# A change to a kernel

A Trainium2 kernel in raw Bass. Each change is traced through the code before it is run; then its result is given, and at the end why.

## The inputs

From the reference program:

~~~python
D_MODEL = 1024
BATCH = 1
SEQ = 512
DEPTH = 1
DEC_BATCH = 8
DEC_SEQ = 8
PAST_LEN = 2048
PAGE_SIZE = 128
NORM_EPS = 1e-6
SSM_D_INNER = 2 * D_MODEL
SSM_HEAD_DIM = 64
SSM_N_HEADS = SSM_D_INNER // SSM_HEAD_DIM
SSM_N_GROUPS = 8
SSM_D_STATE = 128
SSM_CONV_WIDTH = 4
SSM_CONV_DIM = SSM_D_INNER + 2 * SSM_N_GROUPS * SSM_D_STATE
SSM_BC_WIDTH = SSM_N_GROUPS * SSM_D_STATE
SSM_CHUNK = 128
ATTN_HEAD_DIM = 64
ATTN_N_HEADS = D_MODEL // ATTN_HEAD_DIM
ATTN_N_KV_HEADS = 4
ATTN_Q_PER_KV = ATTN_N_HEADS // ATTN_N_KV_HEADS
ATTN_Q_WIDTH = ATTN_N_HEADS * ATTN_HEAD_DIM
ATTN_KV_WIDTH = ATTN_N_KV_HEADS * ATTN_HEAD_DIM
WINDOW = 128
ROPE_THETA = 10000.0
PEER_N_KEYS = 128
PEER_N_EXPERTS = PEER_N_KEYS * PEER_N_KEYS
PEER_HEADS = 8
PEER_QUERY_DIM = 128
PEER_HALF_DIM = PEER_QUERY_DIM // 2
PEER_TOPK = 16
PEER_BLOCK = 128
IN_SPLIT_SIZES = (SSM_D_INNER, SSM_CONV_DIM, SSM_N_HEADS, ATTN_Q_WIDTH, ATTN_KV_WIDTH, ATTN_KV_WIDTH, D_MODEL, D_MODEL)
~~~

The reference program's inputs, by name, type and shape:

~~~text
x_prompt: float32 [1, 512, 1024]
x_sample: float32 [8, 8, 1024]
state_conv: float32 [1, 8, 3, 4096]
state_ssm: float32 [1, 8, 32, 64, 128]
cache_k_window: float32 [1, 8, 128, 4, 64]
cache_v_window: float32 [1, 8, 128, 4, 64]
norm_mix_w: float32 [1, 1024]
w_in: float32 [1, 1024, 9760]
conv_w: float32 [1, 4, 4096]
conv_b: float32 [1, 4096]
dt_bias: float32 [1, 32]
a_log: float32 [1, 32]
d_skip: float32 [1, 32]
ssm_norm_w: float32 [1, 2048]
w_ssm_out: float32 [1, 2048, 1024]
attn_sinks: float32 [1, 16]
w_attn_out: float32 [1, 1024, 1024]
w_out: float32 [1, 1024, 1024]
norm_ffn_w: float32 [1, 1024]
peer_w_q: float32 [1, 1024, 1024]
peer_sub_keys: float32 [1, 2, 128, 64]
peer_u: float32 [1, 16384, 1024]
peer_v: float32 [1, 16384, 1024]
norm_final_w: float32 [1024]
~~~

## The kernel

This version passes the check below. Parts that the changes do not touch are left out, as marked.

~~~python
from contextlib import ExitStack
import concourse.bass as bass
from concourse import mybir
import numpy as np
F32 = mybir.dt.float32
F32R = mybir.dt.float32r
U32 = mybir.dt.uint32
ALU = mybir.AluOpType
ACT = mybir.ActivationFunctionType
AX = mybir.AxisListType
P = 128
D = 1024
KD = D // P
SEQ = 512
SB, SL = 8, 8
NS = SB * SL
T = SEQ + NS
HT = T // 2
CHUNKS = SEQ // P
NC = CHUNKS + 1
INNER = 2 * D
CI = INNER // P
NH, HP, NG = 32, 64, 8
# ... lines 24 to 27 left out
UA = UNITS + SB // 2
GA_AT = UA - 2 * KD
PU = CHUNKS * NG
SU = NC * NG
# ... lines 32 to 39 left out
N_DT = 0
N_XBC = 1
N_Z = N_XBC + CX
N_QKV = N_Z + CI
N_GA = N_QKV + 12
N_ATT = N_GA + KD
N_SSM = N_ATT + KD
# ... lines 47 to 66 left out
P_DT, P_XBC, P_QKV = N_DT, N_XBC, N_Z
P_ATT = P_QKV + 12
P_SSM = P_ATT + KD
P_OUT = P_SSM + 2 * KD
P_PQ = P_OUT + KD
P_SHIFT = N_PQ - P_PQ
# ... lines 73 to 77 left out
class Idx:
    def __init__(self, base, i=0, stride=0):
        self.b, self.i, self.s = base, i, stride
        self.par = base % 2
        if isinstance(i, int):
            base, i, stride = base + i * stride, 0, 0
        self.v = base + i * stride if stride else base
        self.half = base // 2 + i * (stride // 2) if stride else base // 2
        self.first = not stride and base < 2
        self.quart = (self.b - N_V) // 4 + i * (stride // 4)
def plus(n, k):
    return Idx(n.b + k, n.i, n.s)
def slot_of(n):
    return n.b % 2 if n.b < N_V else (2, 3, 1, 0)[(n.b - N_V) % 4]
# ... lines 92 to 110 left out
def at(t, i):
    if isinstance(i, int):
# ... lines 113 to 116 left out
def chunk(c):
    return (c * P, P) if not isinstance(c, int) or c < CHUNKS else (SEQ, NS)
def tokens_of(c):
    return (c * P, P) if c < CHUNKS else (DT, P)
def dram(t, i):
    if isinstance(i, int):
        return t[i]
    return t[bass.ds(i, 1)].rearrange("a p c -> (a p) c")
def dram3(t, i):
    if isinstance(i, int):
        return t[:, i]
    return t[:, bass.ds(i, 1)].rearrange("p a i t -> (p a) i t")
def build(nc, xT, wt, pu, pv, consts, params, subk, conv_in, ropes, amask, smask, s_in, kct, kc, vc,
# ... lines 130 to 136 left out
    with ctx:
# ... lines 138 to 161 left out
        whi = [put(split_r, f"whi{i}", [P, KD, P], F32R) for i in range(2)]
        wlo = [put(split_r, f"wlo{i}", [P, KD, P], F32R) for i in range(2)]
        HH = put(h_r, "h_hi", [P, KD, T], F32R)
        HL = put(h_r, "h_lo", [P, KD, T], F32R)
# ... lines 166 to 217 left out
        S = put(s_r, "state", [P, INNER])
# ... lines 219 to 251 left out
        SC = [put(a_r, f"scores{i}", [P, 4, 2 * WIN]) for i in range(2)]
        AM4 = [put(a_r, f"att_small{i}", [P, 6, 4]) for i in range(2)]
        z_r = over(r2)
        ATT = put(z_r, "att", [P, KD, T])
# ... lines 256 to 292 left out
        whi += [put(e_r, f"whi{i}", [P, KD, P], F32R) for i in (2, 3)]
        wlo += [put(e_r, f"wlo{i}", [P, KD, P], F32R) for i in (2, 3)]
# ... lines 295 to 302 left out
        PS = [ctx.enter_context(nc.psum_tensor(f"ps{i}", [P, 512], F32)) for i in range(8)]
# ... lines 304 to 331 left out
        hi_done, split_ready, tile_done = sem("hi_done"), sem("split_ready"), sem("tile_done")
        slot_used = [sem(f"slot_used{i}") for i in range(2)]
# ... lines 334 to 336 left out
        dve_own = sem("dve_own")
# ... lines 338 to 345 left out
        y_ready, y_used, sd_ready, s_ready = [sem(n) for n in ("y_ready", "y_used", "sd_ready", "s_ready")]
        bms_ready, ubs_ready, off_ready, s0d_ready, cs_ready, cs_used = [
            sem(n) for n in ("bms_ready", "ubs_ready", "off_ready", "s0d_ready", "cs_ready", "cs_used")]
# ... lines 349 to 360 left out
        ga_half, ga_used, sig_ready = [sem(n) for n in ("ga_half", "ga_used", "sig_ready")]
# ... lines 362 to 373 left out
        def _(sp):
            def load(n, src):
                if not n.first:
                    sp.wait_ge(split_ready, n.v - 1)
                sp.dma_start(raw[n.par][:, :], src).then_inc(raw_in[n.par], 16)
# ... lines 379 to 381 left out
            with sp.Fori(1, ahead) as i:
# ... lines 383 to 421 left out
            for v in range(2 * NG):
# ... lines 423 to 425 left out
                sp.wait_ge(cs_used, 2 * v + 2)
# ... lines 427 to 435 left out
            load(Idx(N_QKV + 4), dram(wt, N_QKV + 4))
            load(Idx(N_QKV + 5), dram(wt, N_QKV + 5))
            load(Idx(N_QKV + 6), dram(wt, N_QKV + 6))
            with sp.Fori((N_QKV + 5) // 2 + 1, (N_GA + 3) // 2) as i:
# ... lines 440 to 455 left out
            with sp.Fori((N_GA + 5) // 2, N_V // 2) as i:
# ... lines 457 to 460 left out
            def load_v(n, v):
                sp.dma_start(raw[slot_of(n)][:, :], dram(v_tiles, v)).then_inc(v_in[slot_of(n)], 16)
# ... lines 463 to 467 left out
            for j in range(2, 4):
                sp.wait_ge(split_ready, N_V + j - 3)
                load_v(Idx(N_V + j), j)
            with sp.Fori(1, ET // 4) as i:
                for j in range(4):
                    n = Idx(N_V + j, i, 4)
                    sp.wait_ge(split_ready, n.v - 3)
                    load_v(n, i * 4 + j)
        @block.gpsimd
        def _(pool):
            def low(n):
                slot = slot_of(n)
                pool.wait_ge(hi_done, n.v + 1)
                hi = whi[slot][:, :, :].rearrange("p k c -> p (k c)")
                lo = wlo[slot][:, :, :].rearrange("p k c -> p (k c)")
                pool.tensor_tensor(lo, raw[n.par][:, :], hi.bitcast(F32), ALU.subtract).then_inc(split_ready, 1)
# ... lines 484 to 490 left out
            with pool.Fori(0, (N_Z + 1) // 2) as i:
# ... lines 492 to 527 left out
            low(Idx(N_QKV + 2))
            with pool.Fori((N_QKV + 3) // 2, N_GU // 2) as i:
# ... lines 530 to 547 left out
        def _(pe):
            def project(n, p, xh, xl, k0=0, first=True, last=True, norm=None, l0=0):
                slot = slot_of(n)
                pe.wait_ge(split_ready, n.v + 1)
                if first and not p.first:
                    pe.wait_ge(slot_used[p.par], p.half)
                for k in range(KD):
                    if norm is not None:
                        pe.wait_ge(h_ready, norm * KD + k + 1)
                    for w, x in ((whi, xh), (whi, xl), (wlo, xh)):
                        for h in range(2):
                            mm = pe.matmul(PS[2 * p.par + h][:, 0:HT], w[slot][:, k, :],
                                           x[:, k0 + k + (l0 if x is xl else 0), h * HT:(h + 1) * HT],
                                           start=first and k == 0 and w is whi and x is xh,
                                           stop=last and k == KD - 1 and w is wlo)
                mm.then_inc(tile_done, 1)
            def square_sum(count, buf, start=False, stop=False):
                pe.wait_ge(sq_ready, count + 1)
                for h in range(2):
                    mm = pe.matmul(PS[4 + h][:, 0:HT], ONES[:, :], SQ[buf][:, h * HT:(h + 1) * HT],
# ... lines 568 to 575 left out
            project(Idx(N_DT), Idx(P_DT), HH, HL, norm=0)
            for k in range(2):
                project(Idx(N_XBC + k), Idx(P_XBC + k), HH, HL)
            with pe.Fori(1, CX // 2 - 2) as i:
                for k in range(2):
                    project(Idx(N_XBC + k, i, 2), Idx(P_XBC + k, i, 2), HH, HL)
# ... lines 582 to 588 left out
            for k in range(2):
                project(Idx(N_Z - 4 + k), Idx(P_QKV - 4 + k), HH, HL)
# ... lines 591 to 601 left out
            for k in range(2):
                project(Idx(N_Z - 2 + k), Idx(P_QKV - 2 + k), HH, HL)
# ... lines 604 to 628 left out
            def scores_cb(u):
# ... lines 630 to 633 left out
                if u >= 3:
                    pe.wait_ge(y_used, u - 2)
# ... lines 636 to 659 left out
            def past_part(g, i):
                w, b = divmod(i, SB)
                v, lo = 2 * g + w, 256 + P * w + SL * b
                if i == 0:
                    pe.wait_ge(y_used, PU + g - 2)
# ... lines 665 to 670 left out
            def new_part(g, i):
# ... lines 672 to 676 left out
                if b == 0 and q >= 2:
                    pe.wait_ge(cs_used, q - 1)
# ... lines 679 to 682 left out
            def project_z(m, past=None, new=None):
                n = Idx(N_Z + m)
                slot = slot_of(n)
                pe.wait_ge(split_ready, n.v + 1)
                for h in range(2):
                    if m:
                        pe.wait_ge(zs_ready, 2 * m + h - 1)
                    for k in range(KD):
                        for i, (w, x) in enumerate(((whi, HH), (whi, HL), (wlo, HH))):
                            mm = pe.matmul(PS[2 + h][:, 0:HT], w[slot][:, k, :], x[:, k, h * HT:(h + 1) * HT],
                                           start=k == 0 and i == 0, stop=k == KD - 1 and i == 2)
                        if k == KD - 1:
                            mm.then_inc((z_half, tile_done)[h], 1)
                        if k % 4 == 3:
                            for j in range(8 * h + k - 3, 8 * h + k + 1):
                                if past is not None:
                                    past_part(past, j)
                                if new is not None:
# ... lines 701 to 705 left out
                for r in range(4):
                    h = 4 * g + r
                    out = bank(u)[64 * (r % 2):64 * (r % 2) + 64, P * (r // 2):P * (r // 2) + NS]
                    mm = pe.matmul(out, XDT[0:NS, h * HP:(h + 1) * HP], SEG[u % 2][0:NS, r, 0:NS],
                                   start=True, stop=True)
                mm.then_inc(y_ready, 1)
                if g < NG - 1:
                    project_z(2 * g + 1, past=g + 1)
                    scores_cb(u + 1)
                    project_z(2 * g + 2, new=g)
                else:
                    project_z(2 * g + 1, new=g)
            for k in range(2):
                p = Idx(P_QKV - 2 + k)
                pe.wait_ge(slot_used[p.par], p.half + 1)
            pe.wait_ge(silu_done, CI + 2)
            turn_x(0)
            turn_b(0)
            pe.wait_ge(acum_copied, 1)
            pe.wait_ge(silu_done, CX)
            scores_cb(0)
            turn_x(1)
            turn_b(1)
            for u in range(PU):
                unit(u)
            pe.wait_ge(mt_ready, PU + 1)
            project_z(0, past=0)
            for g in range(NG):
# ... lines 734 to 742 stand in the diff
            for k in (10, 11):
                p = Idx(P_QKV + k)
                pe.wait_ge(slot_used[p.par], p.half + 1)
            pe.wait_ge(rope_done, 10)
            for c in range(NC):
                t0, L = chunk(c)
                for k in range(2):
                    lo = (c % 2) * 2 * P + k * P
                    pe.transpose(PS[4 + c // 2][0:L, lo:lo + P], VT[k][:, t0:t0 + L], ident)
            for k in range(2):
                pe.transpose(PS[7][:, k * P:(k + 1) * P], KP[:, k, SEQ:SEQ + WIN], ident)
                mm = pe.transpose(PS[7][0:NS, (2 + k) * P:(3 + k) * P], KP[:, k, WIN + SEQ:WIN + T], ident)
            mm.then_inc(v_turned, 1)
            def scores_sample(u):
                pe.wait_ge(blk_staged, 1)
                pe.wait_ge(cache_in[u - UNITS], 64)
                for k in range(2):
                    b = 2 * (u - UNITS) + k
                    for g in range(AKV):
                        a, o = 64 * (g % 2), 32 * g
                        lhs = QS[a:a + 64, b, (g // 2) * 32:(g // 2) * 32 + 32]
                        ps = PS[2 * (u % 2) + k][o:o + 32, :]
                        pe.matmul(ps[:, 0:WIN], lhs, KCS[b][a:a + 64, g // 2, :], start=True, stop=True)
                        mm = pe.matmul(ps[:, WIN:WIN + NS], lhs, KP[a:a + 64, g // 2, WIN + SEQ:WIN + T],
                                       start=True, stop=True)
                mm.then_inc(sc_ready, 1)
            def scores(u):
                n, g = divmod(u, AKV)
                if u >= 2:
                    pe.wait_ge(sc_used, u - 1)
                if u >= UNITS:
                    scores_sample(u)
                    return
                a = 64 * (g % 2)
                for r in range(4):
                    lo = (r % 2) * 2 * WIN
                    mm = pe.matmul(PS[2 * (g % 2) + r // 2][:, lo:lo + 2 * WIN],
                                   QT[a:a + 64, (g // 2) * 4 + r, n * P:(n + 1) * P],
                                   KP[a:a + 64, g // 2, n * P:n * P + 2 * WIN], start=True, stop=True)
                mm.then_inc(sc_ready, 1)
# ... lines 783 to 793 left out
                    for r in range(4):
                        mm = pe.transpose(PS[4 + half][:, r * P:(r + 1) * P],
                                          SC[u % 2][:, r, half * WIN:(half + 1) * WIN], ident)
                mm.then_inc(pt_ready, 1)
            def values(u):
                n, g = divmod(u, AKV)
                pe.wait_ge(pt_copied, u + 1)
                if u >= UNITS:
                    v = u - UNITS
                    pe.wait_ge(o_done, UNITS // 2 + v)
                    for k in range(2):
                        for g in range(AKV):
                            a, o, q = 64 * (g % 2), 64 * k + 32 * (g // 2), P * k + 32 * g
                            out = PS[6][a:a + 64, o:o + 32]
                            pe.matmul(out, VCS[2 * v + k][:, g * DH:(g + 1) * DH], PT[:, 0, q:q + 32],
                                      start=True, stop=False)
                            mm = pe.matmul(out, VK[0:NS, NC, g * DH:(g + 1) * DH], PT[0:NS, 1, q:q + 32],
                                           start=False, stop=True)
                    mm.then_inc(pv_ready, 1)
                    return
                if u and g % 2 == 0:
                    pe.wait_ge(o_done, u // 2)
                a = 64 * (g % 2)
                for half in range(2):
                    mm = pe.matmul(PS[6][a:a + 64, :], VK[:, n + half, g * DH:(g + 1) * DH],
                                   PT[:, half, :], start=half == 0, stop=half == 1)
                mm.then_inc(pv_ready, 1)
            def gate_half(u):
                m, h = divmod(u - GA_AT, 2)
# ... lines 823 to 843 stand in the diff
            def group_sums(g, first=False):
                pe.wait_ge(zsq_ready, g * 2 + 2)
                if not first:
                    pe.wait_ge(zstd, g)
                for k in range(2):
                    for h in range(2):
                        mm = pe.matmul(PS[4 + h][:, 0:HT], ONES[:, :], SQZ[k][:, h * HT:(h + 1) * HT],
                                       start=k == 0, stop=k == 1)
                    mm.then_inc(zsq_used, 1)
            group_sums(0, first=True)
            pe.wait_ge(o_done, UNITS // 2 + SB // 2)
            for k in range(2):
                project(Idx(N_ATT + k), Idx(P_ATT + k), OH, OL)
                group_sums(k + 1)
            with pe.Fori(1, KD // 2 - 1) as i:
                for k in range(2):
                    project(Idx(N_ATT + k, i, 2), Idx(P_ATT + k, i, 2), OH, OL)
                    group_sums(i * 2 + (k + 1))
            for k in range(2):
                project(Idx(N_ATT + KD - 2 + k), Idx(P_ATT + KD - 2 + k), OH, OL)
                if k == 0:
                    group_sums(KD - 1)
            with pe.Fori(0, KD // 2) as i:
                for j in range(2):
                    n = [Idx(N_SSM + 3 * j + k, i, 6) for k in range(3)]
                    project(n[0], Idx(P_SSM + 2 * j, i, 4), HH, HL)
                    p = Idx(P_SSM + 2 * j + 1, i, 4)
                    if j == 0:
                        pe.wait_ge(yn_done, NG // 2)
                    project(n[1], p, YHA, YL, last=False)
                    if j == 0:
                        pe.wait_ge(yn_done, NG)
                    project(n[2], p, YHB, YL, first=False, l0=KD)
            pe.wait_ge(merged, KD)
            for k in range(2):
                project(Idx(N_OUT + k), Idx(P_OUT + k), MH, ML)
            square_sum(KD, 0, start=True)
            with pe.Fori(1, KD // 2) as i:
                for k in range(2):
                    project(Idx(N_OUT + k, i, 2), Idx(P_OUT + k, i, 2), MH, ML)
                    square_sum(i * 2 + (KD - 1 + k), 1 - k)
            square_sum(2 * KD - 1, 1, stop=True)
            def key_scores(h, k, p, first=False):
                pe.wait_ge(slot_used[p.par], p.half + 1)
# ... lines 888 to 897 left out
            def single(n):
                p, slot = plus(n, -P_SHIFT), slot_of(n)
                pe.wait_ge(split_ready, n.v + 1)
                pe.wait_ge(slot_used[p.par], p.half)
                for k in range(KD):
                    for w, x in ((whi, HH), (whi, HL), (wlo, HH)):
                        mm = pe.matmul(PS[2 * p.par][:, 0:DT], w[slot][:, k, :], x[:, k, 0:DT],
                                       start=k == 0 and w is whi and x is HH, stop=k == KD - 1 and w is wlo)
                mm.then_inc(tile_done, 1)
            def query(n, norm=None):
                project(n, plus(n, -P_SHIFT), HH, HL, norm=norm)
# ... lines 909 to 915 left out
            with pe.Fori(0, 2) as i:
                for j in range(2):
                    n = Idx(N_PQ + 5 + 3 * j, i, 6)
                    single(n)
                    single(plus(n, 1))
                    key_scores(i * 2 + (2 + j), j, plus(n, -1 - P_SHIFT))
                    query(plus(n, 2))
            for j in range(2):
                n = Idx(N_PQ + 17 + 3 * j)
                single(n)
                single(plus(n, 1))
                key_scores(6 + j, j, plus(n, -1 - P_SHIFT))
                if j == 0:
                    query(plus(n, 2))
# ... lines 930 to 943 left out
            for k in range(KD):
                for x in (HH, HL):
                    mm = pe.matmul(PS[4 + k // 4][:, k % 4 * P:(k % 4 + 1) * P],
                                   x[:, k, DT:T].bitcast(F32), ident, start=x is HH, stop=x is HL)
            mm.then_inc(hs_ready, 1)
            turn_parts(1, first=True)
            with pe.Fori(2, NC) as r:
# ... lines 951 to 965 left out
            def gate_turn(t, n, par, first=False):
                gates(t, first=first)
                for x in range(2 - par):
                    single(plus(n, x))
            for t in range(4):
                gate_turn(t, Idx(N_GU + (0, 2, 3, 5)[t]), t % 2, first=t == 0)
            with pe.Fori(0, BLOCKS // 2) as i:
# ... lines 973 to 975 left out
            with pe.Fori(0, LATE_U // 2) as i:
                for k in range(2):
                    single(Idx(N_LU + k, i, 2))
            def down(n, v, first=False):
                s = slot_of(n)
                b = (n.b - N_V) % 4
                pe.wait_ge(split_ready, n.v + 1)
                pe.wait_ge(act_ready, v + 1)
                order = (1, 3, 4, 5, 6, 7, 2, 0) if first else range(KD)
                for d in order:
                    if first and d in (0, 2):
                        p = Idx(N_V - 1 - P_SHIFT - (d == 2))
                        pe.wait_ge(slot_used[p.par], p.half + 1)
                    for w, x in ((whi, ACH), (whi, ACL), (wlo, ACH)):
                        mm = pe.matmul(PS[d][:, 0:DT], w[s][:, d, :], x[b][:, :],
                                       start=first and w is whi and x is ACH, stop=False)
                mm.then_inc(tile_done, 1)
            for j in range(4):
                down(Idx(N_V + j), j, first=j == 0)
            with pe.Fori(1, ET // 4 - 1) as i:
# ... lines 996 to 998 left out
            def last_block(d):
                for j in range(1, 4):
                    s = slot_of(Idx(N_ALL - 4 + j))
                    for w, x in ((whi, ACH), (whi, ACL), (wlo, ACH)):
                        mm = pe.matmul(PS[d][:, 0:DT], w[s][:, d, :], x[j][:, :], start=False,
                                       stop=j == 3 and w is wlo)
                mm.then_inc(sums_ready, 1)
            pe.wait_ge(split_ready, N_ALL)
# ... lines 1007 to 1025 left out
        def _(act):
            def halves(dst, p, func, **kw):
                for h in range(2):
                    ins = act.activation(dst[:, h * HT:(h + 1) * HT], PS[2 * p.par + h][:, 0:HT], func, **kw)
                return ins
            def norm(turn, src, before=None):
# ... lines 1032 to 1038 left out
                for h in range(2):
                    ins = act.activation(TMP[0][:, h * HT:(h + 1) * HT], PS[4 + h][:, 0:HT], ACT.Sqrt,
# ... lines 1041 to 1050 left out
            def high(n, lag=2):
                slot = slot_of(n)
                if lag:
                    act.wait_ge(tile_done, n.v - lag + 1)
                if n.b < N_V:
                    act.wait_ge(raw_in[n.par], n.half * 16 + 16)
                else:
                    act.wait_ge(v_in[slot], n.quart * 16 + 16)
                act.activation(whi[slot][:, :, :].rearrange("p k c -> p (k c)"), raw[slot][:, :], ACT.Copy)\
# ... lines 1060 to 1066 left out
            for h in range(2):
                ins = act.activation(DV[0:NH, h * HT:(h + 1) * HT], PS[h][0:NH, 0:HT], ACT.Identity,
                                     bias=Q[0:NH, Q_DTB:Q_DTB + 1])
            ins.then_inc(slot_used[0], 1)
# ... lines 1071 to 1073 left out
            def fill(n, m, k, first=False):
                high(plus(n, 2))
                if not first:
                    act.wait_ge(conv_done, m - 1)
                lo, hi = PS[2 * n.par], PS[2 * n.par + 1]
                act.activation(PB[k][:, 3:3 + HT], lo[:, 0:HT], ACT.Copy)
                act.activation(PB[k][:, 3 + HT:3 + SEQ], hi[:, 0:SEQ - HT], ACT.Copy)
                act.activation(SBF[k][:, :, 3:3 + SL],
                               hi[:, SEQ - HT:HT].rearrange("p (b j) -> p b j", b=SB), ACT.Copy)
                if not first:
                    act.wait_ge(silu_done, m - 1)
                for h in range(2):
                    ins = act.activation(CO[k][:, h * HT:(h + 1) * HT], (lo, hi)[h][:, 0:HT], ACT.Identity,
                                         bias=Q[:, bass.ds(m + Q_CB, 1)], scale=Q[:, bass.ds(m * 4 + (Q_CW + 3), 1)])
                ins.then_inc(slot_used[n.par], 1)
# ... lines 1089 to 1091 left out
            def conv_pair(i, tile0, fst, prev):
                for k in range(2):
                    n = Idx(N_XBC + k, i, 2)
                    fill(n, i * 2 + k, k, first=fst)
                    if k == 1 or prev is not None:
# ... lines 1097 to 1099 left out
            with act.Fori(1, CI // 2) as i:
                conv_pair(i, (UX, 0), False, (UX, 0))
            conv_pair(CI // 2, (UB, CI), False, (UX, 0))
            with act.Fori(CI // 2 + 1, CX // 2 - 1) as i:
# ... lines 1104 to 1106 left out
            act.activation(ACT_[:, 0:SEQ], PS[4][0:NH, :], ACT.Copy)
            act.activation(ACT_[:, SEQ:T], PS[5][0:NH, 0:NS], ACT.Copy).then_inc(acum_copied, 1)
# ... lines 1109 to 1141 left out
            def take_b(j):
# ... lines 1143 to 1147 left out
                act.activation(BTK[0:L, 2 * q:2 * q + 2, :],
                               PS[0 if c == CHUNKS else 3][0:L, 0:2 * P].rearrange("p (g n) -> p g n", g=2),
                               ACT.Copy).then_inc(b_taken, 1)
            def z_tile(m):
                if m >= 2:
                    act.wait_ge(yz_ready, m - 1)
                for h in range(2):
                    act.wait_ge((z_half, tile_done)[h], (m, N_Z + m)[h] + 1)
                    act.activation(TMP[m % 2][:, h * HT:(h + 1) * HT], PS[2 + h][:, 0:HT], ACT.Silu)\
# ... lines 1157 to 1162 left out
            for u in range(SU):
# ... lines 1164 to 1167 left out
                if u < SU - 1:
# ... lines 1169 to 1173 left out
                if u >= PU and u < SU - 1:
                    z_tile(2 * (u - PU) + 2)
            act.wait_ge(y_used, SU)
# ... lines 1177 to 1182 left out
            def swap(n, m, k, first=False):
                high(plus(n, 2))
                p = plus(n, P_QKV - N_QKV)
                if not first:
                    act.wait_ge(rope_done, m - 1)
                for h in range(2):
                    for q in range(4):
                        o = 32 * (q ^ 1)
                        ins = act.activation(RS[k][32 * q:32 * q + 32, h * HT:(h + 1) * HT],
                                             PS[2 * p.par + h][o:o + 32, 0:HT], ACT.Copy)
                ins.then_inc(rs_ready, 1)
            for k in range(2):
                swap(Idx(N_QKV + k), k, k, first=True)
            with act.Fori(1, 5) as i:
                for k in range(2):
                    swap(Idx(N_QKV + k, i, 2), i * 2 + k, k)
            for k in range(2):
                n = Idx(N_QKV + 10 + k)
                high(plus(n, 2))
                p = plus(n, P_QKV - N_QKV)
                halves(VT[k], p, ACT.Copy).then_inc(slot_used[p.par], 1)
            def weights(u):
                A = AM4[u % 2]
                act.wait_ge(m_ready, u + 1)
                if u >= UNITS:
                    for k in range(2):
                        act.activation(SC[u % 2][:, k, 0:WIN + NS], SC[u % 2][:, k, 0:WIN + NS], ACT.Exp,
                                       bias=A[:, 2, k:k + 1], scale=DH ** -0.5, accum_out=A[:, 4, k:k + 1])
                    act.activation(A[:, 5, 0:2], A[:, 3, 0:2], ACT.Exp).then_inc(p_exp, 1)
                    return
                for r in range(4):
                    act.activation(SC[u % 2][:, r, :], SC[u % 2][:, r, :], ACT.Exp, bias=A[:, 2, r:r + 1],
                                   scale=DH ** -0.5, accum_out=A[:, 4, r:r + 1])
                act.activation(A[:, 5, :], A[:, 3, :], ACT.Exp).then_inc(p_exp, 1)
            def take(u):
                act.wait_ge(pt_ready, u + 1)
                if u >= 1:
                    act.wait_ge(pv_ready, u)
                if u >= UNITS:
                    act.activation(PT[:, 0, 0:2 * P], PS[4][:, 0:2 * P], ACT.Copy)
                    act.activation(PT[0:NS, 1, 0:2 * P], PS[5][0:NS, 0:2 * P], ACT.Copy).then_inc(pt_copied, 1)
# ... lines 1224 to 1247 stand in the diff
                if sem is not None:
                    act.wait_ge(sem, value)
                halves(TMP[buf], p, ACT.Sigmoid).then_inc(slot_used[p.par], 1)
                for k in range(1, tiles):
                    high(plus(n, 2 + k))
            def z_square(g, k, first=False):
                if not first:
                    act.wait_ge(zsq_used, g * 2 + (k - 1))
                act.activation(SQZ[k][:, :], at(UX, g * 2 + k), ACT.Square).then_inc(zsq_ready, 1)
            def z_std(g, first=False):
                act.wait_ge(zsq_used, g * 2 + 2)
                if not first:
                    act.wait_ge(y_scaled, g)
                for h in range(2):
                    ins = act.activation(RINV[:, h * HT:(h + 1) * HT], PS[4 + h][:, 0:HT], ACT.Sqrt,
                                         bias=Q[:, Q_EPS:Q_EPS + 1], scale=float(NG) / INNER)
                ins.then_inc(zstd, 1)
            act.wait_ge(stored, 16 * (6 + 2 * SB))
            act.wait_ge(yz_ready, CI)
            act.wait_ge(pv_ready, UA)
            for h in range(2):
# ... lines 1269 to 1297 stand in the diff
                for k in range(2):
                    gate(Idx(N_SSM + 3 * k, i, 6), Idx(P_SSM + 2 * k, i, 4), k, 3, merged, i * 2 + (k - 1))
            act.wait_ge(tile_done, N_OUT)
            for b, (k0, k1) in enumerate(((0, 2), (2, KD))):
                act.dma_start(X[:, k0:k1, :], xT.rearrange("p (k t) -> p k t", k=KD)[:, k0:k1, :])\
                    .then_inc(x_again[b], 16)
            norm(1, X, lambda k: (high(Idx(N_OUT + 2 + k)),
                                  act.wait_ge(slot_used[Idx(P_OUT + k).par], Idx(P_OUT + k).half + 1)))
            def queries(n, h, k, first=False):
                high(plus(n, 2))
                if not first:
                    act.wait_ge(score_ready, h - 1)
                halves(QP[k], plus(n, -P_SHIFT), ACT.Copy).then_inc(slot_used[n.par], 1)
            def early(n, u):
                p, k = plus(n, -P_SHIFT), u.par
                high(plus(n, 2))
                if not u.first:
                    act.wait_ge(act_out[k], u.half * 16)
                act.activation(TMP[k][:, 0:DT], PS[2 * p.par][:, 0:DT], ACT.Gelu).then_inc(slot_used[p.par], 1)
                act.wait_ge(slot_used[p.par], p.half + 1)
                act.dma_start(dram(act_dram, u.v), TMP[k][:, 0:DT]).then_inc(act_out[k], 16)
            def take_scores(h, k, first=False):
                act.wait_ge(score_ready, h + 1)
                if not first:
                    act.wait_ge(head_done, h - 1)
                for j in range(2):
                    act.activation(SCO[k][:, 0:CHUNKS, j, :],
                                   PS[4 + j][:, :].rearrange("p (c n) -> p c n", c=CHUNKS), ACT.Copy)
                    ins = act.activation(SCO[k][:, CHUNKS, j, :], PS[6 + j][:, 0:P], ACT.Copy)
# ... lines 1327 to 1335 left out
            with act.Fori(0, 2) as i:
                for j in range(2):
                    n = Idx(N_PQ + 5 + 3 * j, i, 6)
                    for k in range(2):
                        early(plus(n, k), Idx(2 + 2 * j + k, i, 4))
                    take_scores(i * 2 + (2 + j), j)
                    queries(plus(n, 2), i * 2 + (3 + j), 1 - j)
            for j in range(2):
                n = Idx(N_PQ + 17 + 3 * j)
                for k in range(2):
                    early(plus(n, k), Idx(10 + 2 * j + k))
                take_scores(6 + j, j)
                if j == 0:
                    queries(plus(n, 2), 7, 1)
# ... lines 1350 to 1359 left out
            act.activation(HS[:, 0:D // 2], PS[4][:, :], ACT.Copy)
            act.activation(HS[:, D // 2:D], PS[5][:, :], ACT.Copy).then_inc(hs_done, 1)
            gate_exp(1)
            with act.Fori(2, NC) as r:
# ... lines 1364 to 1378 left out
            def g_block(b, buf, first, base, stride, i, last=False):
                if not first:
                    act.wait_ge(g_out[buf], (b - buf) * 8)
                for t in range(4):
                    for k in range(QUADS):
                        act.wait_ge(g_ready, b * 16 + (4 * t + k + 1))
                        out = GB[buf][:, :, 16 * t + 4 * k:16 * t + 4 * k + 4]
                        act.activation(out, PS[4 + k][:, :].rearrange("p (i t) -> p i t", t=4), ACT.Copy)\
                            .then_inc(g_copied, 1)
                        if not last or t < 3:
# ... lines 1389 to 1396 left out
            with act.Fori(0, BLOCKS // 2 - 1) as i:
                g_block(i * 2 + 1, 1, False, BLOCK_U, 2 * BLOCK_U, i)
                g_block(i * 2 + 2, 0, False, 2 * BLOCK_U, 2 * BLOCK_U, i)
            for b in (BLOCKS - 2, BLOCKS - 1):
                g_block(b, b % 2, False, b * BLOCK_U, 0, 0, last=b == BLOCKS - 1)
# ... lines 1402 to 1406 left out
            with act.Fori(0, LATE_U // 2 - 1) as i:
# ... lines 1408 to 1422 left out
            with act.Fori(0, ET // 4 - 1) as i:
# ... lines 1424 to 1427 left out
            def weigh(k):
                act.activation(YO[:, k, :], X[:, k, :], ACT.Copy, scale=Q[:, Q_FIN + k:Q_FIN + k + 1])\
# ... lines 1430 to 1455 left out
        def _(dve):
            own = Chain(dve, dve_own)
            def halves(p, dst, src, op):
                for h in range(2):
                    cut = slice(h * HT, (h + 1) * HT)
                    ins = dve.tensor_tensor(dst[:, cut], PS[2 * p.par + h][:, 0:HT], src[:, cut], op)
# ... lines 1462 to 1467 left out
            def norm_h(turn, src, w0):
                dve.wait_ge(std_ready, turn + 1)
                own.link(dve.reciprocal(RINV[:, :], TMP[0][:, :]))
                for k in range(KD):
                    own.link(dve.scalar_tensor_tensor(TMP[k % 2][:, :], src[:, k, :], Q[:, w0 + k:w0 + k + 1],
                                                      RINV[:, :], ALU.mult, ALU.mult))
                    split(HH[:, k, :], HL[:, k, :], TMP[k % 2][:, :]).then_inc(h_ready, 1)
# ... lines 1475 to 1479 left out
            dve.wait_ge(slot_used[0], 1)
# ... lines 1481 to 1495 left out
            def conv(i, k, first=False):
                m = i * 2 + k
                n = Idx(N_XBC + k, i, 2)
                dve.wait_ge(slot_used[n.par], n.half + 1)
# ... lines 1500 to 1506 left out
                own.mark(dve.tensor_copy(SBF[k][:, :, 0:3], CIN[:, m] if isinstance(m, int) else
                                         CIN[:, bass.ds(m, 1), :, :].rearrange("p a b j -> p (a b) j")))
                for tap in range(3):
# ... lines 1510 to 1512 left out
                    if tap == 2:
                        own.mark(dve.tensor_copy(at(COP, m), PB[k][:, SEQ:SEQ + 3]))
                        dst = COS_[:, m] if isinstance(m, int) else \
# ... lines 1516 to 1524 left out
            with dve.Fori(1, CX // 2 - 2) as i:
# ... lines 1526 to 1555 left out
            def prep(j):
# ... lines 1557 to 1562 left out
                for dst, w in ((XDT, DTK), (XDD, DTE)):
                    ins = dve.tensor_tensor(dst[0:L, q * 512:(q + 1) * 512].rearrange("p (h d) -> p h d", d=HP), x,
                                            bc(w[0:L, c, q * 8:(q + 1) * 8], HP), ALU.mult)
                    if w is DTK:
# ... lines 1567 to 1597 left out
            def back(u):
# ... lines 1599 to 1609 left out
                dve.nop(nofuse=True).then_inc(y_used, 1)
            def add_states(g, w):
                v = 2 * g + w
                dve.wait_ge(s0d_ready, v + 1)
                for half in range(2):
                    dve.wait_ge(cs_ready, 2 * v + half + 1)
                    part = S0[v % 8][:, 4 * half:4 * half + 4, :]
                    dve.tensor_tensor(part, part,
                                      PS[(7, 1)[half]][:, :].rearrange("p (b c) -> p b c", b=4),
                                      ALU.add).then_inc(cs_used, 1)
            def back_sample(g):
# ... lines 1621 to 1625 left out
                dve.tensor_tensor(e, e, PS[4 + u % 3][:, 256:512].rearrange("p (w t) -> p w t", w=2)[:, :, 0:NS],
                                  ALU.mult).then_inc(y_used, 1)
                own.wait()
                dve.wait_ge(y_used, u + 1)
# ... lines 1630 to 1661 left out
            def rope(p, m, k, dst, first=False):
                dve.wait_ge(rs_ready, m + 1)
                halves(p, RT[k], CS[:, 0, :], ALU.mult).then_inc(slot_used[p.par], 1)
                own.mark(dve.tensor_tensor(RS[k][:, :], RS[k][:, :], CS[:, 1, :], ALU.mult))
                own.wait()
                dve.wait_ge(slot_used[p.par], p.half + 1)
                dve.tensor_tensor(dst, RT[k][:, :], RS[k][:, :], ALU.add).then_inc(rope_done, 1)
            dve.wait_ge(rope_in, 16)
            for k in range(2):
                rope(Idx(P_QKV + k), k, k, QT[:, k, :])
            with dve.Fori(1, 4) as i:
                own.enter(i, 1, 4)
                for k in range(2):
                    rope(Idx(P_QKV + k, i, 2), i * 2 + k, k, at(QT, i * 2 + k))
                own.leave(3)
            for k in range(2):
                rope(Idx(P_QKV + 8 + k), 8 + k, k, KP[:, k, WIN:WIN + T])
# ... lines 1679 to 1735 left out
            def take_sample(u):
                v = u - UNITS
                dve.wait_ge(pv_ready, u + 1)
                cut = slice(SEQ + 2 * SL * v, SEQ + 2 * SL * (v + 1))
                o = PS[6][:, 0:2 * KD * SL].rearrange("p (k m j) -> p m k j", k=2, m=KD)
                hi = OH[:, :, cut].rearrange("p m (k j) -> p m k j", k=2)
                own.link(dve.tensor_copy(hi, o))
                dve.tensor_tensor(OL[:, :, cut].rearrange("p m (k j) -> p m k j", k=2), o, hi.bitcast(F32),
# ... lines 1744 to 1760 left out
                if u > UNITS:
                    take_sample(u - 1)
                if u < UA - 2:
                    front(u + 2)
            take_sample(UA - 1)
            def att(n, p, m, buf):
                dve.wait_ge(tile_done, n.v + 1)
                dve.wait_ge(sig_ready, m + 1)
                halves(p, at(ATT, m), TMP[buf], ALU.mult).then_inc(slot_used[p.par], 1)
            def yn(g, yh):
                dve.wait_ge(zstd, g + 1)
                own.link(dve.reciprocal(RINV[:, :], RINV[:, :]))
                for k in range(2):
                    y = at(UX, g * 2 + k)
                    m = g * 2 + k
                    ins = dve.scalar_tensor_tensor(y, y, Q[:, bass.ds(m + Q_SNW, 1)],
                                                   RINV[:, :], ALU.mult, ALU.mult)
                    if k == 0:
                        own.mark(ins)
                ins.then_inc(y_scaled, 1)
                own.wait()
                dve.wait_ge(y_scaled, g + 1)
                for k in range(2):
                    y, hi = at(UX, g * 2 + k), yh(k)
                    own.link(dve.tensor_copy(hi, y))
                    ins = dve.tensor_tensor(at(YL, g * 2 + k), y, hi.bitcast(F32), ALU.subtract)
                    if k == 0:
                        own.mark(ins)
                ins.then_inc(yn_done, 1)
# ... lines 1790 to 1800 stand in the diff
                with dve.Fori(first, last) as i:
                    own.enter(i, first, 12)
                    att_pair(i, half)
                    own.leave(last - first)
            def merge(i, k):
                n, p, g = Idx(N_SSM + 3 * k + 2, i, 6), Idx(P_SSM + 2 * k + 1, i, 4), Idx(P_SSM + 2 * k, i, 4)
                m = i * 2 + k
                dve.wait_ge(tile_done, n.v + 1)
                dve.wait_ge(slot_used[g.par], g.half + 1)
                halves(p, TMP[k], TMP[k], ALU.mult).then_inc(slot_used[p.par], 1)
                own.wait()
                dve.wait_ge(slot_used[p.par], p.half + 1)
                own.link(dve.tensor_tensor(TMP[k][:, :], TMP[k][:, :], at(ATT, m), ALU.add))
                dve.nop(nofuse=True)
                split(at(MH, m), at(ML, m), TMP[k][:, :]).then_inc(merged, 1)
            with dve.Fori(0, KD // 2) as i:
                own.enter(i, 0, 6)
                for k in range(2):
                    merge(i, k)
                own.leave(KD // 2)
            def residual(i, k):
                n, p = Idx(N_OUT + k, i, 2), Idx(P_OUT + k, i, 2)
                dve.wait_ge(tile_done, n.v + 1)
                x = at(X, i * 2 + k)
                halves(p, x, x, ALU.add).then_inc(slot_used[p.par], 1)
            dve.wait_ge(x_again[0], 16)
            for k in range(2):
                residual(0, k)
            dve.wait_ge(x_again[1], 16)
            with dve.Fori(1, KD // 2) as i:
# ... lines 1831 to 1835 left out
            for k in range(2):
                p = Idx(P_OUT + KD - 2 + k)
                dve.wait_ge(slot_used[p.par], p.half + 1)
            norm_h(1, X, Q_FFN)
            def head(i, k):
# ... lines 1841 to 1862 left out
                for dst, src in ((TV, TVH), (TI, TIH)):
                    out = dst[:, :, bass.ds(h, 1), :, :].rearrange("p c a j k -> p c (a j k)")
                    ins = dve.tensor_copy(out, src[:, :, :, :].rearrange("p c j k -> p c (j k)"))
                    if dst is TV:
# ... lines 1867 to 1870 left out
            with dve.Fori(0, PH // 2) as i:
# ... lines 1872 to 1885 left out
            def route(c):
                L = P
                for dst, src in ((TVC, TV), (TIC, TI)):
                    s = src[0:L, c, :, :, :] if isinstance(c, int) else \
# ... lines 1890 to 1915 left out
                if not isinstance(c, int) or 0 < c < CHUNKS:
# ... lines 1917 to 1934 left out
                dve.wait_ge(gexp, 1 if isinstance(c, int) and c == CHUNKS else c + 2)
# ... lines 1936 to 1947 left out
            with dve.Fori(1, CHUNKS) as c:
# ... lines 1949 to 1967 left out
            def row_dot(s, b, landed):
                row = GR[b]
                dve.wait_ge(row_in[b], landed * 16 + 16)
                dot = DOT[:, s:s + 1] if isinstance(s, int) else DOT[:, bass.ds(s, 1)]
# ... lines 1972 to 1980 left out
            with dve.Fori(0, BLOCKS // 2) as i:
# ... lines 1982 to 1985 left out
            def low(n):
                slot = slot_of(n)
                dve.wait_ge(hi_done, n.v + 1)
                hi = whi[slot][:, :, :].rearrange("p k c -> p (k c)")
                lo = wlo[slot][:, :, :].rearrange("p k c -> p (k c)")
                dve.tensor_tensor(lo, raw[slot][:, :], hi.bitcast(F32), ALU.subtract).then_inc(split_ready, 1)
            def row_add(s, b, landed):
                dve.wait_ge(row_in[b], landed * 16 + 16 * (ROWS // RING + 1))
                own.wait()
                w = RW[:, s:s + 1] if isinstance(s, int) else RW[:, bass.ds(s, 1)]
# ... lines 1996 to 1998 left out
            def acts(b, v, n, first=False):
                dve.wait_ge(gated_in[b], n.quart * 32 + 32)
                own.link(dve.tensor_tensor(GE[b][:, :], GE[b][:, :], G2[b][:, :], ALU.mult))
                if not first:
                    dve.wait_ge(tile_done, n.v - 3)
                split(ACH[b][:, :], ACL[b][:, :], GE[b][:, :]).then_inc(act_ready, 1)
            dve.wait_ge(split_ready, N_LU)
# ... lines 2006 to 2020 left out
            with dve.Fori(1, ET // 4) as i:
# ... lines 2022 to 2109 left out
    half = DH // 2
# ... lines 2111 to 2172 left out
~~~

## The check

Each version is built for the chip and then run in the instruction-level simulator with its race detector on. The run must end, and the outputs must be finite and agree with the reference within bounds. A version can fail by a data race, a semaphore race, a deadlock, NaN or inf, wrong values, a read of memory that it has not written, or a refusal by the build. The simulator fills memory that was never written with NaN and refuses most reads of bytes that still belong to an earlier tile.

## Change 1, to the kernel above

~~~diff
--- before.py
+++ after.py
@@ -734,9 +734,19 @@
                 unit_sample(g)
             pe.wait_ge(zs_ready, 2 * CI)
             project(Idx(N_QKV), Idx(P_QKV), HH, HL)
-            pe.wait_ge(cs_used, 4 * NG)
-            pe.wait_ge(y_used, SU)
-            project(Idx(N_QKV + 1), Idx(P_QKV + 1), HH, HL)
+            n, p = Idx(N_QKV + 1), Idx(P_QKV + 1)
+            slot = slot_of(n)
+            pe.wait_ge(split_ready, n.v + 1)
+            pe.wait_ge(slot_used[p.par], p.half)
+            for h in range(2):
+                if h:
+                    pe.wait_ge(cs_used, 4 * NG)
+                    pe.wait_ge(y_used, SU)
+                for k in range(KD):
+                    for w, x in ((whi, HH), (whi, HL), (wlo, HH)):
+                        mm = pe.matmul(PS[2 * p.par + h][:, 0:HT], w[slot][:, k, :], x[:, k, h * HT:(h + 1) * HT],
+                                       start=k == 0 and w is whi and x is HH, stop=k == KD - 1 and w is wlo)
+            mm.then_inc(tile_done, 1)
             with pe.Fori(1, 6) as i:
                 for k in range(2):
                     project(Idx(N_QKV + k, i, 2), Idx(P_QKV + k, i, 2), HH, HL)
@@ -823,21 +833,24 @@
                 n = Idx(N_GA + m)
                 slot = slot_of(n)
                 pe.wait_ge(split_ready, n.v + 1)
-                if u > GA_AT:
+                if m:
                     pe.wait_ge(ga_used, u - GA_AT)
                 for k in range(KD):
                     for w, x in ((whi, HH), (whi, HL), (wlo, HH)):
-                        mm = pe.matmul(PS[7][:, 0:HT], w[slot][:, k, :], x[:, k, h * HT:(h + 1) * HT],
+                        mm = pe.matmul(PS[3 if u == GA_AT else 7][:, 0:HT], w[slot][:, k, :], x[:, k, h * HT:(h + 1) * HT],
                                        start=k == 0 and w is whi and x is HH, stop=k == KD - 1 and w is wlo)
                 mm.then_inc((ga_half, tile_done)[h], 1)
+            gate_half(GA_AT)
             pe.wait_ge(v_tok, 1)
-            for u in range(2):
-                scores(u)
+            scores(0)
+            pe.wait_ge(ga_used, 1)
+            scores(1)
+            gate_half(GA_AT + 1)
             for u in range(UA):
                 turn(u)
                 if u < UA - 2:
                     scores(u + 2)
-                if u >= GA_AT:
+                if u >= GA_AT + 2:
                     gate_half(u)
                 values(u)
             pe.wait_ge(sc_used, UA)
@@ -1224,24 +1237,26 @@
                     return
                 act.activation(PT[:, 0, :], PS[4][:, :], ACT.Copy)
                 act.activation(PT[:, 1, :], PS[5][:, :], ACT.Copy).then_inc(pt_copied, 1)
-            for u in range(2):
-                weights(u)
             def store_gate(u):
                 m, h = divmod(u - GA_AT, 2)
                 act.wait_ge((ga_half, tile_done)[h], (m, N_GA + m)[h] + 1)
                 if m:
                     act.wait_ge(ga_out[h], 16 * m)
                 cut = RINV[:, h * HT:(h + 1) * HT]
-                act.activation(cut, PS[7][:, 0:HT], ACT.Copy).then_inc(ga_used, 1)
+                act.activation(cut, PS[3 if u == GA_AT else 7][:, 0:HT], ACT.Copy).then_inc(ga_used, 1)
                 act.wait_ge(ga_used, u - GA_AT + 1)
                 act.dma_start(ga_dram[m, :, h * HT:(h + 1) * HT], cut).then_inc(ga_out[h], 16)
                 if h:
                     high(Idx(N_GA + m + 2))
+            store_gate(GA_AT)
+            for u in range(2):
+                weights(u)
+            store_gate(GA_AT + 1)
             for u in range(UA):
                 take(u)
                 if u < UA - 2:
                     weights(u + 2)
-                if u >= GA_AT:
+                if u >= GA_AT + 2:
                     store_gate(u)
             def gate(n, p, buf, tiles, sem=None, value=None):
                 high(plus(n, 2))
@@ -1269,29 +1284,32 @@
                 act.wait_ge(ga_out[h], 16 * KD)
             def gate_back(m, k):
                 act.dma_start(TMP[k][:, :], dram(ga_dram, m)).then_inc(ga_back[k], 16)
-            def att_gate(n, p, i, k, last=False):
+            def att_gate(n, p, i, k, first=False, last=False):
                 m = i * 2 + k
+                z_std(m, first=first and k == 0)
+                if not (last and k):
+                    for j in range(2):
+                        z_square(m + 1, j)
+                    if not (first and k == 0):
+                        p = plus(p, -1)
+                        act.wait_ge(slot_used[p.par], p.half + 1)
+                    gate_back(m + 1, 1 - k)
                 act.wait_ge(ga_back[k], i * 16 + 16)
                 act.activation(TMP[k][:, :], TMP[k][:, :], ACT.Sigmoid).then_inc(sig_ready, 1)
                 high(plus(n, 2))
-                z_std(m, first=isinstance(m, int) and m == 0)
-                if not (last and k):
-                    for j in range(2):
-                        z_square(m + 1, j)
+            gate_back(0, 0)
+            for k in range(2):
+                z_square(0, k, first=True)
+            for k in range(2):
+                att_gate(Idx(N_ATT + k), Idx(P_ATT + k), 0, k, first=True)
+            with act.Fori(1, KD // 2 - 1) as i:
+                for k in range(2):
+                    att_gate(Idx(N_ATT + k, i, 2), Idx(P_ATT + k, i, 2), i, k)
+            for k in range(2):
+                att_gate(Idx(N_ATT + KD - 2 + k), Idx(P_ATT + KD - 2 + k), KD // 2 - 1, k, last=True)
+            for k in range(2):
+                p = Idx(P_ATT + KD - 2 + k)
                 act.wait_ge(slot_used[p.par], p.half + 1)
-                if not last:
-                    gate_back(m + 2, k)
-            for k in range(2):
-                gate_back(k, k)
-            for k in range(2):
-                z_square(0, k, first=True)
-            for k in range(2):
-                att_gate(Idx(N_ATT + k), Idx(P_ATT + k), 0, k)
-            with act.Fori(1, KD // 2 - 1) as i:
-                for k in range(2):
-                    att_gate(Idx(N_ATT + k, i, 2), Idx(P_ATT + k, i, 2), i, k)
-            for k in range(2):
-                att_gate(Idx(N_ATT + KD - 2 + k), Idx(P_ATT + KD - 2 + k), KD // 2 - 1, k, last=True)
             for k in range(2):
                 gate(Idx(N_SSM + 3 * k), Idx(P_SSM + 2 * k), k, 3)
             with act.Fori(1, KD // 2) as i:
@@ -1790,11 +1808,11 @@
             def att_pair(i, half):
                 for k in range(2):
                     m = i * 2 + k
-                    att(Idx(N_ATT + k, i, 2), Idx(P_ATT + k, i, 2), m, k)
                     if half:
                         yn(m, lambda j: at(YHB, (i * 2 + (k - KD // 2)) * 2 + j))
                     else:
                         yn(m, lambda j: at(YHA, m * 2 + j))
+                    att(Idx(N_ATT + k, i, 2), Idx(P_ATT + k, i, 2), m, k)
             dve.wait_ge(o_done, UNITS // 2 + SB // 2)
             for half in range(2):
                 first, last = KD // 4 * half, KD // 4 * (half + 1)
~~~

### Trace

1. The hunks, in diff order.
- PE, tile N_QKV+1: `project` is unrolled half by half. The waits `cs_used >= 4*NG` and `y_used >= SU` move between the halves. Banks PS[0] and PS[1].
- PE, gate halves: `gate_half(GA_AT)` moves ahead of `v_tok` into PS[3], and `gate_half(GA_AT + 1)` follows `scores(1)` in PS[7]. A `ga_used >= 1` wait is added and the loop gates from GA_AT+2.
- ACT, `store_gate`: the same two halves move before and after `weights(0..1)`. RINV, ga_dram, ga_used, ga_out.
- ACT, `att_gate`: `z_std` and `z_square` come first and `gate_back(m + 1, 1 - k)` replaces `gate_back(m + 2, k)`. The slot_used wait is on the previous tile. TMP[0..1], ga_back.
- DVE, `att_pair`: `yn` before `att`.

2. Numbers. KD=8, HT=288, CI=16 and CX=32, so N_Z=33, N_QKV=49, N_GA=61, N_ATT=69, N_SSM=77, P_QKV=33, P_ATT=45, P_SSM=53. UNITS=16, UA=20, GA_AT=4, SU=40.

3. Hunk 1. P_QKV+1 = 34 has parity 0, so the halves go to PS[0] and PS[1]. `slot_used[0] >= 17` equals what `project` waited for. Does the first half now overwrite something that cs_used or y_used protected? `add_states` reads `PS[(7, 1)[half]]`, which are banks 7 and 1. `back_sample` reads `PS[4 + u % 3]`, and the z tiles use banks 2 and 3. Bank 0 does not appear among the readers behind these two semaphores. Bank 1 is written only after both waits.
The printed reader of bank 0 in this phase is `take_b` for chunk 4, whose BTK result feeds the sample units that PE has already issued. The bodies of `turn_x` and `turn_b` and the head of `unit_sample` are left out. The printed `past_part` wait of `PU + g - 2` has shown PE y_used >= 37 by g=7, so all prompt `back` calls are over.

4. Accumulation in hunk 1: each bank gets one start at k=0, whi, HH, and a stop at k=7, wlo. The Trainium skill says that a first matmul clears bits only in its own bank and quadrants, so the halves do not disturb each other. One `tile_done` increment follows, the same count as before. The skill says that matmuls complete in program order, so PS[0] is finished when it fires. DVE's and ACT's work behind cs_used and y_used needs no later PE result among the printed lines, so the inner wait makes no cycle.

5. `gate_half(4)`, m=0, h=0, writes PS[3]. Its last user was tile P_QKV+10 = 43 (banks 2 and 3), copied to VT by ACT. PE waited `slot_used[p.par] >= p.half + 1` for k=10 before the transposes. `split_ready >= 62` needs `high(61)`, which ACT issues ahead of copying VT[0]. The SP loop from 28 to 31 appears to cover tiles 56 to 63, since 53 to 55 are loaded singly and the next loop starts at 33. No new dependence appears here.

6. Does `scores(1)` collide with PS[3]? It writes PS[2] and PS[3]. `pe.wait_ge(ga_used, 1)` stands before it, and ga_used is raised by the ACT copy out of PS[3]. `scores(0)` uses PS[0] and PS[1], freed by the k=11 wait. Closed by the added wait.

7. `gate_half(5)` writes PS[7], which held the K transposes counted in `v_turned`. `if m:` gives m=0, so the function itself waits only for split_ready. PE has passed `v_tok >= 1`. The printed ACT code between VT and `weights` copies nothing from PS[7], and GpSimd cannot read PSUM, so DVE reads it in lines 1679 to 1735, left out. Whether v_tok follows the PS[7] copy cannot be seen. The single v_turned for banks 4 to 7 suits one copy batch. This stays the least visible point.

8. Order on ACT: `store_gate(4)` waits ga_half 1, with no dependence on scores, then raises ga_used to 1. `weights(0)` and `weights(1)` wait m_ready. `scores(1)` needs ga_used 1, already given. `store_gate(5)` waits tile_done 62, from `gate_half(5)`, which follows `scores(1)` on PE with nothing of ACT's between. Then `high(63)` waits tile_done 62 and its load. No cycle. At u=6, PE waits ga_used 2 and `store_gate(6)` waits ga_half 2 and ga_out[0] 16. At u=19, PE waits 15 and ACT waits tile_done 69. The 16 halves are each run once, and both sides choose bank 3 for u=4 alone.

9. `att_gate`, first trip. `gate_back(0,0)` fills TMP[0]. `z_std(0)` waits zsq_used 2, from `group_sums(0, first=True)`, which precedes PE's o_done wait. RINV is free, since ga_out was waited to 16*KD just above. `z_square(1, j)` waits zsq_used 1 and 2. `gate_back(1,1)` needs no slot wait: the earlier users of TMP[1] are over under `yz_ready >= CI` and `pv_ready >= UA`, both waited. Then sigmoid, and `high(71)` waits tile_done 70, the first ATT project.

10. m=1: `z_std(1)` waits zsq_used 4 and y_scaled 1. PE reaches `group_sums(1)` after tile 69, with zsq_ready 4 and zstd 1 given at m=0. DVE's `yn(0)` now comes first and gives y_scaled 1 without any later sigmoid. p-1 = 45, parity 1: wait slot_used[1] >= 23, which `att(0)` raises after reading TMP[0] with sig_ready 1. `gate_back(2,0)` follows. ga_back[1] 16 has come from `gate_back(1,1)`.

11. Middle trip, i=1, k=0, m=2: `plus` gives base 44, parity 0, half 22+1, wait 24. That is tile 46 = `att(1)`, so TMP[1] is free for `gate_back(3,1)`. ga_back[0] must be 32, from rows 0 and 2. Last: m=6 waits 26 on parity 0 (tile 50) and loads row 7. m=7 loads nothing and waits ga_back[1] 64, from rows 1, 3, 5, 7. One load per semaphore is in flight at a time, so the shared-count hazard of the DMA page does not arise. The two trailing waits, 26 and 27, free both TMP halves before `gate`.

12. Cycle in steady state? `z_std(m)` needs group_sums(m), hence tile 69+m-1, whose `high` ran in att_gate(m-3) and whose bank was freed by `att(m-3)`. `yn(m-1)` follows `att(m-2)` on DVE, which needs sig_ready m-1, given earlier. Every dependence points backward.

13. DVE swap. `yn(0)` writes YHA and YL before tile 69 finishes. Are those bytes still in use? zstd 1 stands behind ACT's waits on `stored` and `pv_ready >= UA`, so attention reads and stores are over. The PE reads of OH and OL overlapped earlier `yn` calls too, but the layout is left out. For the own counter, swapping changes no mark count per pass. ATT is read in `merge` after `slot_used[p.par] >= p.half + 1`, raised by a later DVE instruction of a FIFO queue than any `att`, so the last att write is complete.

14. Weighing. No semaphore threshold, bank reuse or cycle fails among the printed lines. The riskiest new access is the PS[3] half against `scores(1)`, closed by `pe.wait_ge(ga_used, 1)`. What stays unseen is whether v_tok covers the DVE read of PS[7] and whether bank 0 has another late reader. A race at either would be the first failure. The forecast is a pass.

Verdict before the run: it passes the check (chance of passing: 82 in 100).

### Result

The version passed the check. It also gave the right result on a Trainium2 chip.

## Why change 1 passed

A near version failed with a data race:

~~~text
PsumBankConflict: PSUM bank conflict (core 0): DVE READ(ps6) and the earlier PE WRITE(ps6) both use PSUM bank 6, partitions 0-31, and nothing orders them: the earlier instruction is PE instruction #3702 and engine DVE is only synchronized with PE instructions through #3688.
Prior Instruction I-4550 :  PE Matmult out=[dt.float32@ps6_set:[[512, 128], [1, 288]]] in=[dt.float32r@h_lo_56_set+2304:[[4608, 128], [1, 288]], dt.float32r@whi1_52_set+512:[[1024, 128], [1, 128]]] start_tensor_calc=False stop_tensor_calc=False tile_size=(128, 128) tile_position=(0, 0) 
[cut]
~~~

From that version to this one:

~~~diff
--- before.py
+++ after.py
@@ -838,13 +838,13 @@
                 for k in range(KD):
                     for w, x in ((whi, HH), (whi, HL), (wlo, HH)):
-                        mm = pe.matmul(PS[6 if u == GA_AT else 7][:, 0:HT], w[slot][:, k, :], x[:, k, h * HT:(h + 1) * HT],
+                        mm = pe.matmul(PS[3 if u == GA_AT else 7][:, 0:HT], w[slot][:, k, :], x[:, k, h * HT:(h + 1) * HT],
                                        start=k == 0 and w is whi and x is HH, stop=k == KD - 1 and w is wlo)
                 mm.then_inc((ga_half, tile_done)[h], 1)
             gate_half(GA_AT)
             pe.wait_ge(v_tok, 1)
-            for u in range(2):
-                scores(u)
+            scores(0)
+            pe.wait_ge(ga_used, 1)
+            scores(1)
             gate_half(GA_AT + 1)
-            pe.wait_ge(ga_used, 1)
             for u in range(UA):
                 turn(u)
@@ -1244,5 +1244,5 @@
                     act.wait_ge(ga_out[h], 16 * m)
                 cut = RINV[:, h * HT:(h + 1) * HT]
-                act.activation(cut, PS[6 if u == GA_AT else 7][:, 0:HT], ACT.Copy).then_inc(ga_used, 1)
+                act.activation(cut, PS[3 if u == GA_AT else 7][:, 0:HT], ACT.Copy).then_inc(ga_used, 1)
                 act.wait_ge(ga_used, u - GA_AT + 1)
                 act.dma_start(ga_dram[m, :, h * HT:(h + 1) * HT], cut).then_inc(ga_out[h], 16)
~~~

The delicate place is `gate_half(GA_AT)`, which now runs before `pe.wait_ge(v_tok, 1)`. At that point PE has just written the V transposes with `PS[4 + c // 2]` (banks 4 to 6) and more transposes into `PS[7]`, signalling `v_turned`.

The near version put this half in `PS[6 if u == GA_AT else 7]`. Its message names a PE matmul into ps6 reading h_lo and whi1, at the offsets, counted in elements, of k=4, h=0; tile 61 uses slot 1. The DVE read of ps6 was synchronized with PE only through #3688, while the write is #3702. Likely the read is the copy of the last V chunk, whose lines are left out.

The passing version uses `PS[3 if u == GA_AT else 7]` in both PE and ACT. Bank 3's last tile is P_QKV+10, and `pe.wait_ge(slot_used[p.par], p.half + 1)` for k=10 precedes the transposes.

The new bank brings one new reuse: `scores(1)` writes PS[2] and PS[3]. `pe.wait_ge(ga_used, 1)` stands before it, raised by ACT's copy out of PS[3]. Removing that wait was not run.

The rule, from the PSUM skill page and the message, is that two engines' accesses to one bank and quadrant must be ordered.

The trace in hindsight. The forecast was right. Steps 5 and 6 decided it: bank 3 is released by the k=10 wait, and `ga_used` orders ACT's copy before `scores(1)`. Recounting the thresholds in steps 3, 5 and 8 to 11, such as 17, 62, 23, 24, 26, 27 and 64, gives the same values. 

Step 7 rested on left-out lines, with the guess "suits one copy batch"; step 3 also left bank 0's other readers unseen, and step 13 the layout. The pass settles these for the simulator, and the near version's message confirms that DVE reads ps6 after the transposes. The trace did not examine earlier users of RINV before the advanced `store_gate(GA_AT)`; the pass covers that for the simulator.

To carry over. When a matmul is moved ahead of a wait that released a group of PSUM banks, check that its target bank is outside that group, and that the next writer of the new bank waits for the evacuating copy.
